# A change to a kernel

A Trainium2 kernel in Tile. Each change is traced through the code before it is run; then its result is given, and at the end why.

## The inputs

From the reference program:

~~~python
D_MODEL = 1024
BATCH = 1
SEQ = 1024
DEPTH = 1
N_MIXERS = 2
N_HYENA_LAYERS = (DEPTH + N_MIXERS - 1) // N_MIXERS
N_NA_LAYERS = DEPTH // N_MIXERS
GRID_W = 64
RMS_EPS = 1e-6
HY_SHORT_CONV = 3
HY_EMB_DIM = 33
HY_N_BANDS = (HY_EMB_DIM - 1) // 2
HY_FILTER_WIDTH = 64
HY_FAST_DECAY_PCT = 0.3
HY_SLOW_DECAY_PCT = 1.5
HY_DECAY_TARGET = 1e-2
NA_HEADS = 16
NA_HEAD_DIM = D_MODEL // NA_HEADS
NA_KH = 8
NA_KW = 16
FFN_HIDDEN = -(-8 * D_MODEL // (3 * 256)) * 256
kernel_name = "hybrid_hyena_natten_encoder"
_drawn_inputs = setup_inputs
def setup_inputs(seed: int = 0) -> dict:
    key = jax.random.key(seed)
    ks = iter(jax.random.split(key, 40))
    nrm = lambda shape, scale: scale * jax.random.normal(next(ks), shape, jnp.float32)
    D, F, NH, NN = D_MODEL, FFN_HIDDEN, N_HYENA_LAYERS, N_NA_LAYERS
    base_decay = jnp.abs(jnp.linspace(math.log(HY_DECAY_TARGET) / HY_SLOW_DECAY_PCT,
                                      math.log(HY_DECAY_TARGET) / HY_FAST_DECAY_PCT, D, dtype=jnp.float32))
    return {
        "x": nrm((BATCH, SEQ, D), 1.0),
        "norm_mix": 1.0 + nrm((DEPTH, D), 0.02),
        "norm_ffn": 1.0 + nrm((DEPTH, D), 0.02),
        "norm_final": 1.0 + nrm((D,), 0.02),
        "hy_w_in": nrm((NH, D, 3 * D), D ** -0.5),
        "hy_b_in": nrm((NH, 3 * D), 0.02),
        "hy_conv_w": nrm((NH, HY_SHORT_CONV, 3 * D), HY_SHORT_CONV ** -0.5),
        "hy_conv_b": nrm((NH, 3 * D), 0.02),
        "hy_f_w1": nrm((NH, HY_EMB_DIM, HY_FILTER_WIDTH), HY_EMB_DIM ** -0.5),
        "hy_f_b1": nrm((NH, HY_FILTER_WIDTH), 0.02),
        "hy_f_w2": nrm((NH, HY_FILTER_WIDTH, HY_FILTER_WIDTH), HY_FILTER_WIDTH ** -0.5),
        "hy_f_b2": nrm((NH, HY_FILTER_WIDTH), 0.02),
        "hy_f_w3": nrm((NH, HY_FILTER_WIDTH, HY_FILTER_WIDTH), HY_FILTER_WIDTH ** -0.5),
        "hy_f_b3": nrm((NH, HY_FILTER_WIDTH), 0.02),
        "hy_f_freq": 1.0 + nrm((NH, HY_FILTER_WIDTH), 0.02),
        "hy_f_wout": nrm((NH, HY_FILTER_WIDTH, 2 * D), HY_FILTER_WIDTH ** -0.5),
        "hy_decay": base_decay * (1.0 + nrm((NH, 2, D), 0.05)),
        "hy_skip": nrm((NH, D), 0.5),
        "hy_w_out": nrm((NH, D, D), D ** -0.5),
        "hy_b_out": nrm((NH, D), 0.02),
        "na_w_qkv": nrm((NN, D, 3 * D), D ** -0.5),
        "na_b_qkv": nrm((NN, 3 * D), 0.02),
        "na_rpb": nrm((NN, NA_HEADS, 2 * NA_KH - 1, 2 * NA_KW - 1), 0.02),
        "na_w_o": nrm((NN, D, D), D ** -0.5),
        "na_b_o": nrm((NN, D), 0.02),
        "ffn_w_gate": nrm((DEPTH, D, F), D ** -0.5),
        "ffn_w_up": nrm((DEPTH, D, F), D ** -0.5),
        "ffn_w_down": nrm((DEPTH, F, D), F ** -0.5),
    }
def setup_inputs(seed=0):
    import zlib
    import numpy as np
    out = dict(_drawn_inputs(seed))
    spreads = {}
    factors = {'norm_mix': 3.148,
     'norm_ffn': 12.898,
     'norm_final': 8.961,
     'hy_b_in': 3.52,
     'hy_conv_b': 3.364,
     'hy_f_b1': 8.0,
     'hy_f_b2': 8.0,
     'hy_f_b3': 8.0,
     'hy_f_freq': 8.0,
     'hy_decay': 3.354,
     'hy_b_out': 22.552}
    for name, (base, spread) in spreads.items():
        noise = np.random.default_rng([zlib.crc32(name.encode()), seed]).standard_normal(out[name].shape)
        drawn = base * np.exp(spread * noise) if base else spread * noise
        out[name] = __import__('jax').numpy.asarray(drawn.astype(out[name].dtype))
    for name, factor in factors.items():
        out[name] = (out[name] * factor).astype(out[name].dtype)
    return out
~~~

## The kernel

This version passes the check below. Parts that the changes do not touch are left out, as marked.

~~~python
from contextlib import ExitStack
import numpy as np
import concourse.bass as bass
import concourse.tile as tile
from concourse import mybir
from concourse.masks import make_identity
from concourse._compat import with_exitstack
F32 = mybir.dt.float32
F32R = mybir.dt.float32r
AF = mybir.ActivationFunctionType
ALU = mybir.AluOpType
AX = mybir.AxisListType
D = 1024
L = 1024
F = 2816
P = 128
NB = 8
TCKW = dict(schedule_with_timeline_sim=True)
POS = (0, 1, 3, 6, 4, 5, 7, 2)
KAPPA = float(np.sqrt(0.5))
EPS = 1e-6
MAGIC = 12582912.0
INV2PI = float(np.float32(1.0 / (2.0 * np.pi)))
PI_IN = float(np.nextafter(np.float32(np.pi), np.float32(0)))
def _two_pi_parts():
    c1 = np.float32(6.28125)
    rest = 2.0 * np.pi - float(c1)
    c2 = np.float32(np.round(rest * 2.0**21) / 2.0**21)
    c3 = np.float32(rest - float(c2))
    return float(c1), float(c2), float(c3)
def constants():
    m = np.arange(P)
    j = np.arange(NB)
    k = np.arange(P)
    n = NB * m[:, None] + j[None, :]
    num = (2 * k + 1)[None, None, :] * n[:, :, None]
    ang = np.pi * (num % 4096) / 2048.0
    c, s = np.cos(ang), np.sin(ang)
    fwd = np.stack([c, -s, s], axis=1).astype(np.float32)
    ct = np.transpose(c, (2, 1, 0)) / 1024.0
    st = np.transpose(s, (2, 1, 0)) / 1024.0
    inv = np.stack([ct, -st], axis=1).astype(np.float32)
    f32 = np.float32
    t = (np.arange(L, dtype=f32) / f32(L - 1)).astype(f32)
    w = (f32(2.0 * np.pi) * np.arange(L, dtype=f32) / f32(L)).astype(f32)
    b0, b1 = f32(1e-4), f32(15.0)
    step = (np.arange(16, dtype=f32) / f32(15)).astype(f32)
    bands = (b0 * (f32(1.0) - step) + b1 * step).astype(f32)
    bands[-1] = b1
    bw = (bands[None, :] * w[:, None]).astype(f32).astype(np.float64)
    feat = np.concatenate([t[:, None], np.cos(bw), -np.sin(bw)], axis=1).astype(f32)
    order = (NB * m[None, :] + j[:, None]).reshape(-1)
    fp = feat[order].T
    feat2 = np.concatenate([fp[:, :512], fp[:, 512:]], axis=0)
    negt = -t[n]
    return {
        "fwd": np.ascontiguousarray(fwd),
        "inv": np.ascontiguousarray(inv),
        "feat": np.ascontiguousarray(feat2),
        "negt": np.ascontiguousarray(negt),
    }
@with_exitstack
def hyena_ffn_kernel(ctx: ExitStack, tc: tile.TileContext, a: dict, out: bass.AP):
    nc = tc.nc
    V, S, G, T = nc.vector, nc.scalar, nc.gpsimd, nc.tensor
    xv = a["x"][0].rearrange("(m j) d -> m j d", j=NB)
    ov = out[0].rearrange("(m j) d -> m j d", j=NB)
    TERMS = ((0, 0), (0, 1), (1, 0))
    sb = ctx.enter_context(tc.tile_pool(name="sb", bufs=1))
    ps = ctx.enter_context(tc.tile_pool(name="ps", bufs=2, space=bass.MemoryType.PSUM))
    def mm_psum(name):
        return ps.tile([P, 1024], F32, tag="mm", name=name)
    def cv_psum(name):
        return ps.tile([P, 1024], F32, tag="cv", name=name)
    def slot(tag, name, shape=(1024,), dt=F32):
        return sb.tile([P, *shape], dt, tag=tag, name=name)
    def small(name, *shape, tag=None, bufs=1, dt=F32):
        return sb.tile([P, *shape], dt, tag=tag or name, name=name, bufs=bufs)
    def load(dst, src):
        return nc.sync.dma_start(dst, src).ins
    def split(hi, lo, src, eng=None):
        S.copy(hi, src)
        (eng or V).tensor_tensor(lo, src, hi.bitcast(F32), ALU.subtract)
    u2 = [
        [slot(f"u{part}{th}", f"u{part}{th}", (NB, 512), F32R) for th in range(2)]
        for part in "hl"
    ]
    def gemm(pt, w, k, first, last, halves=(0, 1)):
        for ti, (wi, ui) in enumerate(TERMS):
            for h in halves:
                T.matmul(
                    pt[:, h * 512 : (h + 1) * 512],
                    w[wi],
                    u2[ui][h][:, k, :],
                    start=first and ti == 0,
                    stop=last and ti == len(TERMS) - 1,
                )
    def split_dma(hi, lo, src):
        S.copy(hi, src)
        S.activation(lo, hi.bitcast(F32), AF.Copy, scale=-1.0)
        G.dma_start(lo.bitcast(F32), src, accum_op=ALU.add)
    def split_y(i, src, eng=None):
        for th in range(2):
            split(u2[0][th][:, i, :], u2[1][th][:, i, :], src[:, th * 512 : (th + 1) * 512], eng)
    ident = small("ident", P)
    make_identity(nc, ident)
    ones = small("ones", 1)
    V.memset(ones, 1.0)
    warm = small("warm", 1)
    S.sqrt(warm, ones)
    def rstd_of(ss, n, nm):
        w = small(nm, 4 * n, tag=f"rs{n}", bufs=2)
        sc, rt, r0, q = (w[:, i * n : (i + 1) * n] for i in range(4))
        V.tensor_scalar(sc, ss, 1.0 / D, EPS, ALU.mult, ALU.add)
        S.sqrt(rt, sc)
        V.reciprocal(r0, rt)
        V.scalar_tensor_tensor(q, sc, -0.5, r0, ALU.mult, ALU.mult)
        V.tensor_tensor(q, q, r0, ALU.mult)
        V.scalar_tensor_tensor(r0, q, 1.5, r0, ALU.add, ALU.mult)
        return r0
    def transpose_in(j, xn):
        pt = cv_psum(f"tp{j}")
        for k in range(NB):
            T.transpose(pt[:, k * P : (k + 1) * P], xn[:, k * P : (k + 1) * P], ident)
        th, js = j // 4, slice(j % 4 * P, (j % 4 + 1) * P)
        split(u2[0][th][:, :, js], u2[1][th][:, :, js], pt.rearrange("p (k m) -> p k m", k=NB))
    def twice(src):
        n, w = src.shape
        return src.rearrange("n (o w) -> n o w", o=1).broadcast_to([n, 2, w])
    c1, c2, c3 = _two_pi_parts()
    w_raw, w_hl = {}, {}
    w_count = [0]
    def w_load(n, tag="wt"):
        wt = slot(tag, f"wt{n}", (NB, P))
        load(wt, a["hy_w_in"][0][:, n * P : (n + 1) * P].rearrange("(k p) c -> p k c", p=P))
        w_raw[n] = wt
    def w_split(n):
        whl = slot(f"whl{w_count[0] % 2}", f"whl{n}", (2, NB, P), F32R)
        w_count[0] += 1
        split_dma(whl[:, 0], whl[:, 1], w_raw.pop(n))
        w_hl[n] = whl[:, 0], whl[:, 1]
    z_psum = {}
    def project(n, ks, halves=(0, 1)):
        if n not in z_psum:
            z_psum[n] = mm_psum(f"z{n}")
        for k in ks:
            gemm(z_psum[n], [x[:, k, :] for x in w_hl[n]], k, k == 0, k == NB - 1, halves)
    cols = small("cols", 120)
    cols2 = small("cols2", 12)
    beta = small("beta", 24)
    edge = small("edge", 24, 2)
    negt = small("negt", NB)
    sums = small("sums", NB)
    fwd01 = slot("fwd01", "fwd01", (2, NB, P))
    fwd = [fwd01[:, 0], fwd01[:, 1], slot("fwd2", "fwd2", (NB, P))]
    inv = slot("inv", "inv", (2, NB, P))
    mc = slot("ct_g", "mc")
    feat, w1, w2 = mc[0:66, 0:512], mc[0:66, 512:640], mc[:, 640:768]
    w3 = mc[:, 768:1024].rearrange("p (h c) -> p h c", h=2)
    rr = slot("ct_d", "rr")
    r1, r2 = rr[0:120, 0:128], rr[0:12, 128:256]
    G.memset(mc[:, 512:1024], 0.0)
    ark = slot("ab_d", "ark", (2, 1024))
    hnn = slot("ab_g", "hnn", (2, 1024))
    gmix = slot("x0", "gmix")
    xs = []
    for jp in range(4):
        xt = slot(("gg0", "gg1", "ss", "cr")[jp], f"xt{jp}", (2, 1024))
        xs += [xt[:, 0], xt[:, 1]]
    def gload(dst, src):
        G.dma_start(dst, src)
    hyena = ExitStack()
    hyena.enter_context(
        tc.manual_schedule(
            engines={
                mybir.EngineType.PE,
                mybir.EngineType.DVE,
                mybir.EngineType.Activation,
                mybir.EngineType.Pool,
                mybir.EngineType.SP,
            }
        )
    )
    load(xs[0], xv[:, 0, :])
    load(gmix, a["norm_mix"].partition_broadcast(P)[:, 0, :])
    load(xs[1], xv[:, 1, :])
    w_load(16)
    load(xs[2], xv[:, 2, :])
    load(xs[3], xv[:, 3, :])
    w_load(8, "hs")
    for q in range(4, 8):
        load(xs[q], xv[:, q, :])
    for i, nm in enumerate(("hy_f_freq", "hy_f_b1", "hy_f_b2", "hy_f_b3")):
        gload(r2[i : i + 1, :].rearrange("n (o w) -> n o w", o=2), twice(a[nm]))
    gload(r2[4:12, :], a["hy_skip"][0].rearrange("(n p) -> n p", p=P))
    gload(feat, a["feat"])
    for h in range(2):
        c = slice(h * 64, (h + 1) * 64)
        gload(w1[h * 33 : (h + 1) * 33, c], a["hy_f_w1"][0])
    def more_small_loads():
        for h in range(2):
            c = slice(h * 64, (h + 1) * 64)
            gload(w2[c, c], a["hy_f_w2"][0])
        for h in range(2):
            c = slice(h * 64, (h + 1) * 64)
            gload(w3[c, h, :].rearrange("n (o w) -> n o w", o=2), twice(a["hy_f_w3"][0]))
        gload(r1[0:24, :], a["hy_b_in"][0].rearrange("(n p) -> n p", p=P))
        gload(r1[24:96, :], a["hy_conv_w"][0].rearrange("w (n p) -> (w n) p", p=P))
        gload(r1[96:120, :], a["hy_conv_b"][0].rearrange("(n p) -> n p", p=P))
        gload(negt, a["negt"])
    xns = {}
    def norm_a(j, eng):
        junk = slot("sT", f"jk{j}")
        S.activation(junk, xs[j], AF.Square, accum_out=sums[:, j : j + 1])
        xn = xns[j] = slot(("s0", "s1", "xz", "vz")[j % 4], f"xn{j}")
        if eng is G:
            G.tensor_tensor(xn, xs[j], gmix, ALU.mult)
        rs = rstd_of(sums[:, j : j + 1], 1, f"ra{j}")
        if eng is G:
            V.tensor_scalar(xn, xn, rs, None, ALU.mult)
        else:
            V.scalar_tensor_tensor(xn, xs[j], rs, gmix, ALU.mult, ALU.mult)
    def norm_b(j):
        transpose_in(j, xns[j])
    def filter_params():
        pc = cv_psum("pc2")
        T.transpose(pc[:, 0:12], r2, ident[0:12, 0:12])
        V.tensor_copy(cols2, pc[:, 0:12])
    def conv_params():
        pc = cv_psum("pc1")
        T.transpose(pc[:, 0:120], r1, ident[0:120, 0:120])
        V.tensor_copy(cols, pc[:, 0:120])
        bi, cw = cols[:, 0:24], [cols[:, 24 + 24 * i : 48 + 24 * i] for i in range(3)]
        V.tensor_tensor(beta, cw[0], cw[1], ALU.add)
        V.tensor_tensor(beta, beta, cw[2], ALU.add)
        V.tensor_tensor(beta, beta, bi, ALU.mult)
        V.tensor_tensor(beta, beta, cols[:, 96:120], ALU.add)
        V.scalar_tensor_tensor(edge[:, :, 0], cw[0], -1.0, bi, ALU.mult, ALU.mult)
        V.scalar_tensor_tensor(edge[:, :, 1], cw[2], -1.0, bi, ALU.mult, ALU.mult)
    mlp_psum = {}
    def mlp_mm(li):
        hin = (feat, hnn[:, 0, 0:512], hnn[:, 1, 0:512])[li]
        pm = mlp_psum[li] = cv_psum(f"pmlp{li}")
        if li < 2:
            T.matmul(pm[:, 0:512], w1 if li == 0 else w2, hin, start=True, stop=True)
        else:
            for h in range(2):
                T.matmul(pm[:, h * 512 : (h + 1) * 512], w3[:, h, :], hin, start=True, stop=True)
    def mlp_angle(li):
        n = 1024 if li == 2 else 512
        ar, kq = ark[:, 0, 0:n], ark[:, 1, 0:n]
        V.tensor_scalar(
            ar, mlp_psum[li][:, 0:n], cols2[:, li + 1 : li + 2], cols2[:, 0:1], ALU.add, ALU.mult
        )
        V.tensor_scalar(kq, ar, INV2PI, MAGIC, ALU.mult, ALU.add)
        V.tensor_scalar(kq, kq, MAGIC, None, ALU.subtract)
        for cc in (c1, c2, c3):
            V.scalar_tensor_tensor(ar, kq, -cc, ar, ALU.mult, ALU.add)
        V.tensor_scalar(ar, ar, PI_IN, -PI_IN, ALU.min, ALU.max)
    def mlp_sin(li):
        n = 1024 if li == 2 else 512
        hn = (hnn[:, 0, 0:512], hnn[:, 1, 0:512], hnn[:, 0, :])[li]
        S.activation(hn, ark[:, 0, 0:n], AF.Sin)
        if li == 2:
            S.copy(hs, hn)
            V.tensor_tensor(hs[64:128], hn[64:128], hs[64:128].bitcast(F32), ALU.subtract)
    yd = ctx.enter_context(tc.tile_pool(name="yd", bufs=1, space=bass.MemoryType.DRAM))
    xb = yd.tile([P, NB, 1024], F32, tag="xb", name="xb")
    ydram = [yd.tile([P, 1024], F32, tag=f"yd{i}", name=f"yd{i}") for i in range(NB - 2)]
    def weights_of(n):
        return (cols[:, 24 + 24 * i + n : 25 + 24 * i + n] for i in range(3))
    def conv_base(z, n):
        _, w1_, _ = weights_of(n)
        S.activation(z, z_psum[n], AF.Identity, bias=beta[:, n : n + 1], scale=w1_)
    def conv_rest(z, n):
        w0, _, w2_ = weights_of(n)
        pt = z_psum.pop(n)
        for o, i, w in (
            (z[:, 128:1024], pt[:, 0:896], w0),
            (z[:, 0:896], pt[:, 128:1024], w2_),
            (z[:, 1:128], pt[:, 896:1023], w0),
# ... lines 282 to 287 left out
    def tap_buf():
        if not tap_bufs:
            two = slot("gg0", "taps", (2, 1024))
            tap_bufs.extend([two[:, 0], two[:, 1], slot("ct_g", "tap2")])
        n_tap[0] += 1
        return tap_bufs[(n_tap[0] - 1) % 3]
    second = {}
    def conv_dma(z, n):
        w0, _, w2_ = weights_of(n)
        pt = z_psum.pop(n)
        ta, tb = tap_buf(), tap_buf()
        S.activation(ta[:, 128:1024], pt[:, 0:896], AF.Copy, scale=w0)
        S.activation(ta[:, 1:128], pt[:, 896:1023], AF.Copy, scale=w0)
        S.copy(ta[:, 0:1], edge[:, n, 0:1])
        G.dma_start(z, ta, accum_op=ALU.add)
        S.activation(tb[:, 0:896], pt[:, 128:1024], AF.Copy, scale=w2_)
        S.activation(tb[:, 896:1023], pt[:, 1:128], AF.Copy, scale=w2_)
        S.copy(tb[:, 1023:1024], edge[:, n, 1:2])
        second[n] = z, tb
    def second_tap(n):
        z, tb = second.pop(n)
        G.dma_start(z, tb, accum_op=ALU.add)
    def ab_tiles(tag, nm):
        ab = slot(tag, nm + "ab", (2, 2, 4, P))
        return ab[:, 0], ab[:, 1]
    def butterfly(av, bv, o, nm, packed=False):
        a23 = av[:, :, 3:1:-1] if packed else av[:, :, 2:4]
        b3 = 2 if packed else 3
        b2 = 3 if packed else 2
        om, op_ = (ALU.add, ALU.subtract) if packed else (ALU.subtract, ALU.add)
        of = o.rearrange("p r q c -> p (r q) c")
        af = av.rearrange("p r q c -> p (r q) c")
        bf = bv.rearrange("p r q c -> p (r q) c")
        ct = slot("ct_d", nm + "ct", (8, P))
        cc = ct[:, 0:4].rearrange("p (r q) c -> p r q c", r=2)
        uu, vv = ct[:, 4:6], ct[:, 6:8]
        d0, d1 = (3, 2) if packed else (2, 3)
        d1s = av[:, ::-1, d1]
        b2s = bv[:, ::-1, b2]
        steps = [
            (cc, av[:, :, 0:2], a23, ALU.add),
            (a23, av[:, :, 0:2], a23, ALU.subtract),
            (uu, bv[:, :, 1], bv[:, :, b3], om),
            (vv, bv[:, :, 1], bv[:, :, b3], op_),
            (o[:, :, 0], cc[:, :, 0], cc[:, :, 1], ALU.add),
            (o[:, :, 4], cc[:, :, 0], cc[:, :, 1], ALU.subtract),
            (of[:, 3:16:12], av[:, :, d0], d1s, ALU.add),
            (of[:, 7:12:4], av[:, :, d0], d1s, ALU.subtract),
            (af[:, 0:6:5], bv[:, :, 0], b2s, ALU.add),
            (af[:, 1:5:3], bv[:, :, 0], b2s, ALU.subtract),
# ... lines 338 to 340 left out
        for n, (dst, x, y, op) in enumerate(steps):
            V.tensor_tensor(dst, x, y, op)
            yield n
        for q, kap in ((1, KAPPA), (5, -KAPPA)):
            V.scalar_tensor_tensor(
                o[:, :, q : q + 2], bv[:, :, 0:2], kap, av[:, :, 0:2], ALU.mult, ALU.add
            )
    def run(steps, n=None):
        for x in steps:
            if x == n:
                return
    def first_level(pt, av, bv, r):
        ar, br = (t[:, r].rearrange("p j c -> p (j c)") for t in (av, bv))
        S.copy(br, pt[:, 512:1024])
        V.tensor_tensor(ar, pt[:, 0:512], br, ALU.add)
        V.tensor_tensor(br, pt[:, 0:512], br, ALU.subtract)
    F_, Z_ = {}, {}
    class Filter:
        def __init__(f, i):
# ... lines 360 to 367 left out
            F_[i] = f
        def windows(f):
            i = f.i
            f.fwh = small(f"fwh{i}", 2, P, tag="fwh", bufs=2, dt=F32R)
            f.fwl = small(f"fwl{i}", 2, P, tag="fwl", bufs=2, dt=F32R)
            split(f.fwh, f.fwl, f.fw)
            S.activation(f.dc, f.dc, AF.Abs)
            f.hw = slot("hw", f"hw{i}", (NB, 2, P))
            for j in range(NB):
                S.activation(f.hw[:, j], f.dc, AF.Exp, scale=negt[:, j : j + 1])
# ... lines 378 to 388 left out
        def taps(f):
            for hf in range(2):
                hv = f.hw[:, 4 * hf : 4 * hf + 4].rearrange("p j h c -> p (j h c)")
                V.tensor_tensor(hv, f.ph[hf], hv, ALU.mult)
            V.memset(f.hw[0:1, 0, 1, :], 0.0)
# ... lines 394 to 403 left out
        def first(f, r):
            if r == 0:
                f.av, f.bv = ab_tiles("ab_g", f"g{f.i}")
            first_level(f.pg[r], f.av, f.bv, r)
        def butterfly(f):
            f.gg = slot("gg1", f"gg{f.i}", (2, NB, P))
            return butterfly(f.av, f.bv, f.gg, f"g{f.i}")
        def absolute(f):
            f.hv = f.hw.rearrange("p j h c -> p (j h c)")
            S.activation(f.hv, f.hv, AF.Abs)
        def norm(f):
            f.l1 = l1s[:, f.i % 2]
            for n in (1024, 512, 256):
                V.tensor_tensor(f.hv[:, 0:n], f.hv[:, 0:n], f.hv[:, n : 2 * n], ALU.add)
            V.tensor_tensor(f.l1, f.hv[:, 0:128], f.hv[:, 128:256], ALU.add)
# ... lines 419 to 422 left out
    def x1_base(b):
        z = blocks[b]
        z.xz = slot("xz", f"xz{b}")
        conv_base(z.xz, 8 + b)
    def x1_rest(b):
        conv_rest(blocks[b].xz, 8 + b)
    def v_conv(b):
        z = blocks[b]
        z.vz = slot("vz", f"vz{b}")
        conv_base(z.vz, 16 + b)
        conv_dma(z.vz, 16 + b)
    def x0_conv(b, last=False):
        z = blocks[b]
        z.x0 = slot("vz" if last else "x0", f"x0{b}")
        conv_base(z.x0, b)
        if last:
            conv_rest(z.x0, b)
        else:
            conv_dma(z.x0, b)
    def signal(b):
        z = blocks[b]
        z.s = slot(f"s{b % 2}", f"sig{b}")
        V.tensor_tensor(z.s, z.vz, z.xz, ALU.mult)
    def turn_signal(b):
        z = blocks[b]
        z.pst = cv_psum(f"pst{b}")
        for j in range(NB):
            T.transpose(z.pst[:, j * P : (j + 1) * P], z.s[:, j * P : (j + 1) * P], ident)
    def turned_signal(b):
        z = blocks[b]
        z.sT = slot("sT", f"sT{b}", (NB, P))
        S.copy(z.sT.rearrange("p j c -> p (j c)"), z.pst)
    def forward_mm(b):
        z = blocks[b]
        z.pp = []
        for r in range(2):
            pt = cv_psum(f"pp{b}_{r}")
            for j in range(NB):
                T.matmul(
                    pt[:, j * P : (j + 1) * P], fwd[r][:, j, :], z.sT[:, j, :], start=True, stop=True
                )
            z.pp.append(pt)
    def forward_first(b, r):
        z = blocks[b]
        if r == 0:
            z.av, z.bv = ab_tiles("ab_d", f"s{b}")
        first_level(z.pp[r], z.av, z.bv, r)
    def forward_rest(b):
        z = blocks[b]
        z.ss = slot("ss", f"ss{b}", (2, NB, P))
        return butterfly(z.av, z.bv, z.ss, f"s{b}")
    def pointwise(b):
        z, gg = blocks[b], F_[b].gg
        z.cr = slot("cr", f"cr{b}", (2, NB, P))
        V.tensor_tensor(z.cr, z.ss[:, 0:1].broadcast_to([P, 2, NB, P]), gg[:, ::-1], ALU.mult)
        V.tensor_tensor(z.ss[:, 0], z.ss[:, 1], gg[:, 0], ALU.mult)
        V.scalar_tensor_tensor(z.ss[:, 1], z.ss[:, 1], -1.0, gg[:, 1], ALU.mult, ALU.mult)
        V.tensor_tensor(z.cr, z.cr, z.ss, ALU.add)
    def inverse(b):
        z = blocks[b]
        av, bv = ab_tiles("ab_d", f"y{b}")
        V.tensor_tensor(av, z.cr[:, :, 0:4], z.cr[:, :, 4:8], ALU.add)
        V.tensor_tensor(bv, z.cr[:, :, 0:4], z.cr[:, :, 4:8], ALU.subtract)
        z.vv = slot("cr", f"vv{b}", (2, NB, P))
        run(butterfly(av, bv, z.vv, f"y{b}", packed=True))
    def inverse_mm(b):
        z = blocks[b]
        z.pn = cv_psum(f"pn{b}")
        T.matmul(z.pn[:, 0:1], F_[b].l1, ones, start=True, stop=True)
        z.py = cv_psum(f"py{b}")
        for j in range(NB):
            o = z.py[:, j * P : (j + 1) * P]
            T.matmul(o, z.vv[:, 1, POS[j], :], inv[:, 0, j, :], start=True, stop=False)
            T.matmul(o, z.vv[:, 0, POS[j], :], inv[:, 1, j, :], start=False, stop=True)
    def skip_scale(b):
        s = blocks[b].s
        S.activation(s, s, AF.Copy, scale=cols2[:, 4 + b : 5 + b])
    def finish(b):
        z = blocks[b]
        rn = small(f"rn{b}", 1, tag="rn", bufs=2)
        V.reciprocal(rn, z.pn[:, 0:1])
        V.scalar_tensor_tensor(z.s, z.py, rn, z.s, ALU.mult, ALU.add)
    def gate(b):
        z = blocks[b]
        V.tensor_tensor(z.s, z.s, z.x0, ALU.mult)
        if b < NB - 2:
            load(ydram[b], z.s)
        else:
            split_y(b, z.s)
    def x_plus_bias(j):
        load(xb[:, j], xv[:, j, :])
    def add_bias(j):
        G.dma_start(xb[:, j], a["hy_b_out"].partition_broadcast(P)[:, 0, :], accum_op=ALU.add)
    norm_a(0, V)
    norm_a(1, G)
    more_small_loads()
    norm_b(0)
    norm_a(2, V)
    norm_b(1)
    filter_params()
    mlp_mm(0)
    norm_a(3, G)
    norm_b(2)
    w_split(16)
    mlp_angle(0)
    norm_b(3)
    w_split(8)
    project(16, range(0, 4), (0,))
    norm_a(4, V)
    norm_a(5, G)
    norm_b(4)
    project(16, range(4, 8), (0,))
    for i in range(3):
        load(fwd[i], a["fwd"][:, i])
    Filter(0)
    w_load(17)
    norm_a(6, V)
    norm_b(5)
    project(8, range(0, 4), (0,))
    norm_a(7, G)
    mlp_sin(0)
    norm_b(6)
    mlp_mm(1)
    mlp_angle(1)
    project(8, range(4, 8), (0,))
    norm_b(7)
    mlp_sin(1)
    mlp_mm(2)
    conv_params()
    project(16, range(NB), (1,))
    hs = slot("hs", "hs", dt=F32R)
    F_[0].windows()
    mlp_angle(2)
    w_split(17)
    load(inv, a["inv"])
    w_load(0)
    v_conv(0)
    mlp_sin(2)
    project(8, range(NB), (1,))
    second_tap(16)
    def period(b):
        nxt = b + 1 < NB
        f = F_[b]
        f.taps_mm()
        x1_base(b)
        f.taps()
        early, late = (17 + b, b) if nxt else (b, None)
        project(early, (0, 1))
        if b > 0:
            second_tap(b - 1)
        if nxt:
            w_split(b)
            w_load(9 + b)
        x1_rest(b)
        signal(b)
# ... lines 578 to 581 left out
        turned_signal(b)
        project(early, (2,))
        f.absolute()
        steps = f.butterfly()
        run(steps, 4)
        forward_mm(b)
        forward_first(b, 0)
        forward_first(b, 1)
        project(early, range(3, NB))
        run(steps)
        f.norm()
        if b > 0:
            skip_scale(b - 1)
            inverse_mm(b - 1)
        if nxt:
            w_split(9 + b)
            if 1 <= b <= 4:
                x_plus_bias(2 * b - 2)
                x_plus_bias(2 * b - 1)
            Filter(b + 1)
            v_conv(b + 1)
            project(b, range(NB))
        run(forward_rest(b))
        if b > 0:
            finish(b - 1)
        if nxt:
            n2 = 18 + b if b + 2 < NB else b + 1
            w_load(n2)
            F_[b + 1].windows()
            second_tap(17 + b)
        pointwise(b)
# ... lines 613 to 615 left out
        if nxt:
            w_split(n2)
            if 1 <= b <= 4:
                add_bias(2 * b - 2)
                add_bias(2 * b - 1)
            if b + 2 < NB:
                w_load(b + 1)
            x0_conv(b)
            project(9 + b, range(NB))
    for b in range(NB - 1):
        period(b)
    hyena.close()
    period(NB - 1)
    x0_conv(NB - 1, True)
    skip_scale(NB - 1)
    wo = a["hy_w_out"][0].rearrange("(k p) d -> p k d", p=P)
# ... lines 632 to 634 left out
    def load_wo(h, q):
        raw = slot(("wt", ("xz", "whl1")[h])[raw_count[0] % 2], f"wo{h}{q}", (2, 512))
        raw_count[0] += 1
        load(raw, wo[:, 2 * q : 2 * q + 2, h * 512 : (h + 1) * 512])
        hl = slot(wo_slots[h][q], f"wohl{h}{q}", (2, 2, 512), F32R)
        (split if h == 0 and q == 0 else split_dma)(hl[:, 0], hl[:, 1], raw)
        wos[h].append((hl[:, 0], hl[:, 1]))
    def reload_y(k):
        yr = slot(("hs", "ct_g", "fwd2", "sT", "hs", "ct_g")[k], f"yr{k}")
        load(yr, ydram[k])
        if k in (0, 1):
            split_y(k, yr)
        else:
            for th in range(2):
                split_dma(u2[0][th][:, k, :], u2[1][th][:, k, :], yr[:, th * 512 : (th + 1) * 512])
    PAIRS = [(j, j + 4) for j in range(4)]
# ... lines 651 to 675 left out
    NF = F // P
    NP = NF // 2
    HD = [yd.tile([P, NP, 512], F32, tag=f"hd{i}", name=f"hd{i}") for i in range(7)]
    X1D = [yd.tile([P, 1024], F32, tag=f"xd{j}", name=f"xd{j}") for j in range(NB)]
    wg, wu, wd = a["ffn_w_gate"][0], a["ffn_w_up"][0], a["ffn_w_down"][0]
    def store(dst, src):
        G.dma_start(dst, src)
    def out_mm(o, h, j, k):
        th, m = divmod(j, 4)
        for ti, (yi, wi) in enumerate(TERMS):
            T.matmul(
                o,
                u2[yi][th][:, k, m * P : (m + 1) * P],
                wos[h][k // 2][wi][:, k % 2, :],
                start=(k == 0 and ti == 0),
                stop=(k == NB - 1 and ti == len(TERMS) - 1),
            )
    sq2a = small("sq2", NB, 2)
    sq2 = [sq2a[:, j] for j in range(NB)]
    def x1_half(j, h, o):
        c = slice(h * 512, (h + 1) * 512)
        V.tensor_tensor(x1[j][:, c], x1[j][:, c], o, ALU.add)
        S.activation(
            slot("junk", f"jq{j}{h}", (512,)), x1[j][:, c], AF.Square, accum_out=sq2[j][:, h : h + 1]
        )
        load(X1D[j][:, c], x1[j][:, c])
# ... lines 702 to 709 left out
    def t_op(nm, hi_tag, lo_tags):
        hi = slot(hi_tag, f"{nm}h", (4, 512), F32R)
        if len(lo_tags) == 1:
            lo = [slot(lo_tags[0], f"{nm}l", (4, 512), F32R)]
        else:
            lo = [slot(t, f"{nm}l{i}", (2, 512), F32R) for i, t in enumerate(lo_tags)]
        tops[nm] = (hi, lo)
# ... lines 717 to 728 left out
    def turned(j):
        pt = cv_psum(f"tp{j}")
        for k in range(NB):
            T.transpose(pt[:, k * P : (k + 1) * P], x1[j][:, k * P : (k + 1) * P], ident)
        return pt.rearrange("p (k m) -> p k m", k=NB)
    def cols_of(m):
        return slice(m * P, (m + 1) * P)
    def top_left(m, pt):
        ms = cols_of(m)
        S.copy(u2[0][0][:, :, ms], pt)
        S.copy(x1[m].rearrange("p (k m) -> p k m", k=NB), pt)
        V.tensor_tensor(u2[1][0][:, :, ms], pt, u2[0][0][:, :, ms].bitcast(F32), ALU.subtract)
    def top_sums(m, pt):
# ... lines 742 to 749 left out
        b12, b22 = pt[:, 0:4], pt[:, 4:8]
        def part(nm, src, eng):
            hi, lo = tops[nm]
            S.copy(hi[:, :, ms], src)
            n = 4 // len(lo)
            for x, l in enumerate(lo):
                ks = slice(x * n, (x + 1) * n)
                eng.tensor_tensor(l[:, :, ms], src[:, ks], hi[:, ks, ms].bitcast(F32), ALU.subtract)
        def first():
            S.copy(t3, b12)
            V.tensor_tensor(t1, b12, left[:, 0], ALU.subtract)
# ... lines 761 to 770 left out
    def b_op(nm):
        if nm in tops:
            hi, lo = tops[nm]
            n = 4 // len(lo)
            return lambda k: (hi[:, k, :], lo[k // n][:, k % n, :])
        th, k0 = {"B11": (0, 0), "B21": (0, 4), "B22": (1, 4), "T4": (1, 0)}[nm]
        return lambda k: (u2[0][th][:, k0 + k, :], u2[1][th][:, k0 + k, :])
    OPS = ("sT", "fwd2", "vz", "s1", "xz")
    RAW = ("x0", "ct_g", "s0", "ct_d")
    n_op, n_raw, n_unit = [0], [0], [0]
    def w_op(nm, src):
        t = slot(OPS[n_op[0] % len(OPS)], nm, (2, 4, P), F32R)
        n_op[0] += 1
        split(t[:, 0], t[:, 1], src)
        return t
    class Unit:
# ... lines 787 to 801 left out
        def begin(u):
            n = n_unit[0] % 2
            n_unit[0] += 1
            u.s = slot(("ab_d", "ss")[n], f"{u.nm}s", (4, 4, P))
            u.uu = slot(("gg1", "hw")[n], f"{u.nm}u", (3, 512))
            ab, u.dc = mm_psum(f"{u.nm}ab"), cv_psum(f"{u.nm}dc")
            u.pa, u.pb, u.pd, u.pc = ab[:, 0:512], ab[:, 512:1024], u.dc[:, 0:512], u.dc[:, 512:1024]
        def product(u, pt, x, src, bn, first, t=None):
            t = w_op(f"{u.nm}{x}", src) if t is None else t
            b = b_op(bn)
            for k in range(4):
                for ti, (wi, ui) in enumerate(TERMS):
# ... lines 814 to 820 left out
                    )
        def p1(u, t=None):
            u.product(u.pa, "a", u.a11, "B11", True, t)
        def p1_out(u):
            S.copy(u.uu[:, 0], u.pa)
        def p2(u, t=None):
            u.product(u.pa, "b", u.a12, "B21", False, t)
        def sums(u, eng):
            eng.tensor_tensor(u.s[:, 0], u.a21, u.a22, ALU.add)
            eng.tensor_tensor(u.s[:, 1], u.s[:, 0], u.a11, ALU.subtract)
        def sum3(u):
            V.tensor_tensor(u.s[:, 2], u.a11, u.a21, ALU.subtract)
        def sum4(u):
            V.tensor_tensor(u.s[:, 3], u.a12, u.s[:, 1], ALU.subtract)
# ... lines 835 to 843 left out
        def end(u, out, early=False):
            if not early:
                u.sum4()
            V.tensor_tensor(out[:, 2], u.uu[:, 2], u.pd, ALU.add)
            u.product(u.pc, "d", u.a22, "T4", False)
            u.product(u.pd, "c", u.s[:, 3], "B22", False)
            u2b = u.uu[:, 1:2].broadcast_to([P, 2, 512])
            V.tensor_tensor(out[:, 0:2], u2b, u.dc.rearrange("p (q c) -> p q c", q=2), ALU.add)
    def w_early(t, src, eng=G):
        split(t[:, 0], t[:, 1], src, eng)
        return t
    seq = (0, 4, 1, 5, 2, 3, 6, 7)
    turns = {}
    def turn(j):
        turns[j] = turned(j)
    def post(j):
        if j < 4:
            top_left(j, turns[j])
        else:
            for f in top_sums(j % 4, turns[j]):
                f()
# ... lines 865 to 915 left out
    held = []
    def pair(i, ug=None, uu_=None):
        put = store if i < NP - 1 else lambda *x: held.append(x)
        g = slot("inv", f"g{i}", (4, 512))
# ... lines 920 to 970 left out
    def load_quad(x, i):
        f, d = divmod(x, 2)
        load(wds[i][:, x], wd[i * 256 + f * P : i * 256 + (f + 1) * P, d * 512 : (d + 1) * 512])
    y1t = slot("ul1", "y1t", (4, 1024))
    y1 = [y1t[:, j] for j in range(4)]
    def load_y1(r, c):
        for q in range(4):
            j, cs = 4 * r + q, slice(c * 512, (c + 1) * 512)
            load(y1[j][:, cs], X1D[j][:, cs])
# ... lines 980 to 989 left out
    SETS = (
# ... lines 991 to 995 left out
    HRAW = ("hs", "wt", "sT", "fwd2")
    n_b = [0]
    BATCH = [(i, min(2, NP - i)) for i in range(0, NP, 2)]
    def hi_lo(tags, nm):
        if len(tags) == 1:
            t = slot(tags[0], nm, (2, 2, 512), F32R)
            return t[:, 0], t[:, 1]
        return tuple(slot(t, nm + t, (2, 512), F32R) for t in tags)
# ... lines 1004 to 1026 left out
    def product2(nm, banks, hx, wsrc, fresh, done, held=0):
        late = len(BATCH) - held
        for bi, (i, n) in enumerate(BATCH[:late]):
            ho, wo_ = operands(nm, hx, wsrc, i, n)
            for q in range(4):
                mms(banks[q], ho, wo_, q, n, fresh, bi == 0, bi == len(BATCH) - 1)
        rest = [(operands(nm, hx, wsrc, i, n), n) for i, n in BATCH[late:]]
        for q in range(4):
            for x, ((ho, wo_), n) in enumerate(rest):
                mms(banks[q], ho, wo_, q, n, fresh, False, x == len(rest) - 1)
            done(q)
    def four(fn, nm):
        ts = [fn(f"{nm}{x}") for x in range(2)]
        return [ts[q // 2][:, q % 2 * 512 : (q % 2 + 1) * 512] for q in range(4)]
    def add(dst, x, y):
        V.tensor_tensor(dst, x, y, ALU.add)
    def into(banks, r, c, then=None):
        def done(q):
            d = y1[4 * r + q][:, c * 512 : (c + 1) * 512]
            add(d, d, banks[q])
            if then:
                then(q)
        return done
    def wq(x):
        return lambda i: wds[i][:, x]
    def less(dst, x, y):
        def src(i):
            w = wds[i]
            V.tensor_tensor(w[:, dst], w[:, x], w[:, y], ALU.subtract)
            return w[:, dst]
        return src
    sqs = small("sqs", 8)
    def square(j, c, e):
        S.activation(
            slot("junk", f"jf{j}{c}", (512,)), y1[j][:, c * 512 : (c + 1) * 512], AF.Square, accum_out=e
        )
    def right(j):
        e, d = sqs[:, j : j + 1], y1[j][:, 512:1024]
        square(j, 1, e)
        V.tensor_scalar(e, e, 1.0 / D, EPS, ALU.mult, ALU.add)
        V.tensor_tensor(d, d, gfin[:, 512:1024], ALU.mult)
    def scale(j):
        w = small(f"rf{j}", 5, tag="rsf", bufs=2)
        e, sc, rt, r0, q = (w[:, i : i + 1] for i in range(5))
        square(j, 0, e)
        V.scalar_tensor_tensor(sc, e, 1.0 / D, sqs[:, j : j + 1], ALU.mult, ALU.add)
        S.sqrt(rt, sc)
        V.reciprocal(r0, rt)
        V.scalar_tensor_tensor(q, sc, -0.5, r0, ALU.mult, ALU.mult)
        V.tensor_tensor(q, q, r0, ALU.mult)
        V.scalar_tensor_tensor(r0, q, 1.5, r0, ALU.add, ALU.mult)
        a, b = y1[j][:, 0:512], y1[j][:, 512:1024]
        V.scalar_tensor_tensor(a, a, r0, gfin[:, 0:512], ALU.mult, ALU.mult)
        load(ov[:, j, 0:512], a)
        S.activation(b, b, AF.Copy, scale=r0)
        load(ov[:, j, 512:1024], b)
    bx = four(mm_psum, "bx")
    product2("p1", bx, 0, wq(B11), True, into(bx, 0, 0))
    y1 += [slot(t, f"y1{4 + j}") for j, t in enumerate(("x0", "ct_g", "s0", "ct_d"))]
    for i in range(NP):
        load_quad(B22, i)
        if i == 3:
            load_y1(1, 1)
    load_y1(0, 1)
    gfin = slot("vz", "gfin")
    load(gfin, a["norm_final"].partition_broadcast(P))
    for i in range(NP):
        load_quad(B21, i)
    load_y1(1, 0)
    by = four(cv_psum, "by")
    product2("p5", by, 4, less(B12, B12, B11), True, into(by, 1, 1))
    product2("p6", bx, 5, less(B12, B22, B12), False, into(bx, 0, 1))
    product2("p3", by, 2, wq(B22), False, into(by, 0, 1, right))
    product2("p7", bx, 6, less(B11, B12, B11), False, into(bx, 1, 1, lambda q: right(4 + q)))
    by = four(cv_psum, "bz")
    product2("p2", by, 1, wq(B21), True, into(by, 0, 0, scale))
    product2("p4", bx, 3, less(B21, B21, B12), False, into(bx, 1, 0, lambda q: scale(4 + q)), 3)
_INS = [
    "x", "norm_mix", "norm_ffn", "norm_final", "hy_w_in", "hy_b_in", "hy_conv_w", "hy_conv_b",
    "hy_f_w1", "hy_f_b1", "hy_f_w2", "hy_f_b2", "hy_f_w3", "hy_f_b3", "hy_f_freq", "hy_f_wout",
    "hy_decay", "hy_skip", "hy_w_out", "hy_b_out", "ffn_w_gate", "ffn_w_up", "ffn_w_down",
]
def kernel(**inputs):
    import concourse.bacc as _bacc
    from concourse.bass_utils import run_bass_kernel_spmd as _run
    nc = _bacc.Bacc("TRN2", target_bir_lowering=False, num_devices=1)
    arrays, args = {}, {}
    data = {n: np.ascontiguousarray(inputs[n]) for n in _INS}
    data.update(constants())
    for name, arr in data.items():
        key = f"in_{name}_dram"
        arrays[key] = arr
        args[name] = nc.dram_tensor(
            key, arr.shape, mybir.dt.from_np(arr.dtype), kind="ExternalInput"
        ).ap()
    out = nc.dram_tensor("out_0_dram", (1, L, D), F32, kind="ExternalOutput").ap()
    with tile.TileContext(nc, **TCKW) as tc:
        hyena_ffn_kernel(tc, args, out)
    r = _run(nc, [arrays], core_ids=[0])
    return r.results[0]["out_0_dram"]
~~~

## The check

Each version is built for the chip and then run in the instruction-level simulator with its race detector on. The run must end, and the outputs must be finite and agree with the reference within bounds. A version can fail by a data race, a semaphore race, a deadlock, NaN or inf, wrong values, a read of memory that it has not written, or a refusal by the build. The simulator fills memory that was never written with NaN and refuses most reads of bytes that still belong to an earlier tile. Tile gives a tile its slot at its first write; tiles of one tag take their slots in the order in which the code first writes them, while other ready work may be reordered; a deadlock over slots is found when the kernel is built.

## Change 1, to the kernel above

~~~diff
--- before.py
+++ after.py
@@ -59,6 +59,39 @@
         "feat": np.ascontiguousarray(feat2),
         "negt": np.ascontiguousarray(negt),
     }
+def packed(inputs, const):
+    def diag2(w):
+        n, c = w.shape
+        o = np.zeros((2 * n, 2 * c), np.float32)
+        o[:n, :c] = w
+        o[n:, c:] = w
+        return o
+    def columns(v, n):
+        return np.asarray(v).reshape(n, P).T
+    i = {k: np.asarray(v)[0] for k, v in inputs.items() if k.startswith("hy_")}
+    both = np.zeros((P, 2, P), np.float32)
+    for h in range(2):
+        for o in range(2):
+            for n in range(64):
+                both[h * 64 + n, h, o * 64 + n] = 1.0
+    vec = [np.tile(np.asarray(inputs[k]).reshape(64), 2)[:, None] for k in
+           ("hy_f_freq", "hy_f_b1", "hy_f_b2", "hy_f_b3")]
+    return {
+        "layer1": np.concatenate([const["feat"], diag2(i["hy_f_w1"])], axis=1),
+        "layers": np.concatenate([diag2(i["hy_f_w2"]), diag2(i["hy_f_w3"])], axis=1),
+        "both": both.reshape(P, 2 * P),
+        "columns": np.concatenate(
+            vec
+            + [
+                columns(i["hy_skip"], NB),
+                columns(i["hy_b_in"], 24),
+                columns(i["hy_conv_w"], 72),
+                columns(i["hy_conv_b"], 24),
+                const["negt"],
+            ],
+            axis=1,
+        ),
+    }
 @with_exitstack
 def hyena_ffn_kernel(ctx: ExitStack, tc: tile.TileContext, a: dict, out: bass.AP):
     nc = tc.nc
@@ -118,15 +151,6 @@
         V.tensor_tensor(q, q, r0, ALU.mult)
         V.scalar_tensor_tensor(r0, q, 1.5, r0, ALU.add, ALU.mult)
         return r0
-    def transpose_in(j, xn):
-        pt = cv_psum(f"tp{j}")
-        for k in range(NB):
-            T.transpose(pt[:, k * P : (k + 1) * P], xn[:, k * P : (k + 1) * P], ident)
-        th, js = j // 4, slice(j % 4 * P, (j % 4 + 1) * P)
-        split(u2[0][th][:, :, js], u2[1][th][:, :, js], pt.rearrange("p (k m) -> p k m", k=NB))
-    def twice(src):
-        n, w = src.shape
-        return src.rearrange("n (o w) -> n o w", o=1).broadcast_to([n, 2, w])
     c1, c2, c3 = _two_pi_parts()
     w_raw, w_hl = {}, {}
     w_count = [0]
@@ -145,21 +169,18 @@
             z_psum[n] = mm_psum(f"z{n}")
         for k in ks:
             gemm(z_psum[n], [x[:, k, :] for x in w_hl[n]], k, k == 0, k == NB - 1, halves)
-    cols = small("cols", 120)
-    cols2 = small("cols2", 12)
+    cp = small("cp", 140)
+    cols2, cols, negt = cp[:, 0:12], cp[:, 12:132], cp[:, 132:140]
     beta = small("beta", 24)
     edge = small("edge", 24, 2)
-    negt = small("negt", NB)
     sums = small("sums", NB)
     fwd01 = slot("fwd01", "fwd01", (2, NB, P))
     fwd = [fwd01[:, 0], fwd01[:, 1], slot("fwd2", "fwd2", (NB, P))]
     inv = slot("inv", "inv", (2, NB, P))
     mc = slot("ct_g", "mc")
-    feat, w1, w2 = mc[0:66, 0:512], mc[0:66, 512:640], mc[:, 640:768]
-    w3 = mc[:, 768:1024].rearrange("p (h c) -> p h c", h=2)
-    rr = slot("ct_d", "rr")
-    r1, r2 = rr[0:120, 0:128], rr[0:12, 128:256]
-    G.memset(mc[:, 512:1024], 0.0)
+    feat, w1 = mc[0:66, 0:512], mc[0:66, 512:640]
+    w2, w3 = mc[:, 640:768], mc[:, 768:896]
+    both = slot("ct_d", "both", (2, P))
     ark = slot("ab_d", "ark", (2, 1024))
     hnn = slot("ab_g", "hnn", (2, 1024))
     gmix = slot("x0", "gmix")
@@ -167,8 +188,6 @@
     for jp in range(4):
         xt = slot(("gg0", "gg1", "ss", "cr")[jp], f"xt{jp}", (2, 1024))
         xs += [xt[:, 0], xt[:, 1]]
-    def gload(dst, src):
-        G.dma_start(dst, src)
     hyena = ExitStack()
     hyena.enter_context(
         tc.manual_schedule(
@@ -181,55 +200,42 @@
             }
         )
     )
+    S.dma_start(mc[0:66, 0:640], a["layer1"])
+    S.dma_start(cp, a["columns"])
+    S.dma_start(mc[:, 640:896], a["layers"])
     load(xs[0], xv[:, 0, :])
     load(gmix, a["norm_mix"].partition_broadcast(P)[:, 0, :])
     load(xs[1], xv[:, 1, :])
+    load(xs[2], xv[:, 2, :])
     w_load(16)
-    load(xs[2], xv[:, 2, :])
     load(xs[3], xv[:, 3, :])
+    load(xs[4], xv[:, 4, :])
     w_load(8, "hs")
-    for q in range(4, 8):
+    for q in range(5, 8):
         load(xs[q], xv[:, q, :])
-    for i, nm in enumerate(("hy_f_freq", "hy_f_b1", "hy_f_b2", "hy_f_b3")):
-        gload(r2[i : i + 1, :].rearrange("n (o w) -> n o w", o=2), twice(a[nm]))
-    gload(r2[4:12, :], a["hy_skip"][0].rearrange("(n p) -> n p", p=P))
-    gload(feat, a["feat"])
-    for h in range(2):
-        c = slice(h * 64, (h + 1) * 64)
-        gload(w1[h * 33 : (h + 1) * 33, c], a["hy_f_w1"][0])
-    def more_small_loads():
-        for h in range(2):
-            c = slice(h * 64, (h + 1) * 64)
-            gload(w2[c, c], a["hy_f_w2"][0])
-        for h in range(2):
-            c = slice(h * 64, (h + 1) * 64)
-            gload(w3[c, h, :].rearrange("n (o w) -> n o w", o=2), twice(a["hy_f_w3"][0]))
-        gload(r1[0:24, :], a["hy_b_in"][0].rearrange("(n p) -> n p", p=P))
-        gload(r1[24:96, :], a["hy_conv_w"][0].rearrange("w (n p) -> (w n) p", p=P))
-        gload(r1[96:120, :], a["hy_conv_b"][0].rearrange("(n p) -> n p", p=P))
-        gload(negt, a["negt"])
-    xns = {}
-    def norm_a(j, eng):
-        junk = slot("sT", f"jk{j}")
-        S.activation(junk, xs[j], AF.Square, accum_out=sums[:, j : j + 1])
+    xns, tps = {}, {}
+    def square(j):
+        S.activation(slot("sT", f"jk{j}"), xs[j], AF.Square, accum_out=sums[:, j : j + 1])
+    rs = {}
+    def rstd(j, n=1):
+        r = rstd_of(sums[:, j : j + n], n, f"ra{j}")
+        for q in range(n):
+            rs[j + q] = r[:, q : q + 1]
+    def scaled(j):
         xn = xns[j] = slot(("s0", "s1", "xz", "vz")[j % 4], f"xn{j}")
-        if eng is G:
-            G.tensor_tensor(xn, xs[j], gmix, ALU.mult)
-        rs = rstd_of(sums[:, j : j + 1], 1, f"ra{j}")
-        if eng is G:
-            V.tensor_scalar(xn, xn, rs, None, ALU.mult)
-        else:
-            V.scalar_tensor_tensor(xn, xs[j], rs, gmix, ALU.mult, ALU.mult)
-    def norm_b(j):
-        transpose_in(j, xns[j])
-    def filter_params():
-        pc = cv_psum("pc2")
-        T.transpose(pc[:, 0:12], r2, ident[0:12, 0:12])
-        V.tensor_copy(cols2, pc[:, 0:12])
+        V.scalar_tensor_tensor(xn, xs[j], rs[j], gmix, ALU.mult, ALU.mult)
+    def turn_in(j):
+        pt = cv_psum(f"tp{j}")
+        for k in range(NB):
+            T.transpose(pt[:, k * P : (k + 1) * P], xns[j][:, k * P : (k + 1) * P], ident)
+        tps[j] = pt.rearrange("p (k m) -> p k m", k=NB)
+    def u_of(part, j):
+        return u2[part][j // 4][:, :, j % 4 * P : (j % 4 + 1) * P]
+    def u_high(j):
+        S.copy(u_of(0, j), tps[j])
+    def u_low(j):
+        V.tensor_tensor(u_of(1, j), tps[j], u_of(0, j).bitcast(F32), ALU.subtract)
     def conv_params():
-        pc = cv_psum("pc1")
-        T.transpose(pc[:, 0:120], r1, ident[0:120, 0:120])
-        V.tensor_copy(cols, pc[:, 0:120])
         bi, cw = cols[:, 0:24], [cols[:, 24 + 24 * i : 48 + 24 * i] for i in range(3)]
         V.tensor_tensor(beta, cw[0], cw[1], ALU.add)
         V.tensor_tensor(beta, beta, cw[2], ALU.add)
@@ -238,32 +244,53 @@
         V.scalar_tensor_tensor(edge[:, :, 0], cw[0], -1.0, bi, ALU.mult, ALU.mult)
         V.scalar_tensor_tensor(edge[:, :, 1], cw[2], -1.0, bi, ALU.mult, ALU.mult)
     mlp_psum = {}
+    def half(t, li):
+        return t[:, li // 2, li % 2 * 512 : (li % 2 + 1) * 512]
     def mlp_mm(li):
-        hin = (feat, hnn[:, 0, 0:512], hnn[:, 1, 0:512])[li]
         pm = mlp_psum[li] = cv_psum(f"pmlp{li}")
-        if li < 2:
-            T.matmul(pm[:, 0:512], w1 if li == 0 else w2, hin, start=True, stop=True)
-        else:
-            for h in range(2):
-                T.matmul(pm[:, h * 512 : (h + 1) * 512], w3[:, h, :], hin, start=True, stop=True)
+        T.matmul(
+            pm[:, 0:512],
+            (w1, w2, w3)[li],
+            feat if li == 0 else half(hnn, li - 1),
+            start=True,
+            stop=True,
+        )
     def mlp_angle(li):
-        n = 1024 if li == 2 else 512
-        ar, kq = ark[:, 0, 0:n], ark[:, 1, 0:n]
+        ar, kq = half(ark, li), half(ark, 3)
         V.tensor_scalar(
-            ar, mlp_psum[li][:, 0:n], cols2[:, li + 1 : li + 2], cols2[:, 0:1], ALU.add, ALU.mult
+            ar, mlp_psum[li][:, 0:512], cols2[:, li + 1 : li + 2], cols2[:, 0:1], ALU.add, ALU.mult
         )
         V.tensor_scalar(kq, ar, INV2PI, MAGIC, ALU.mult, ALU.add)
         V.tensor_scalar(kq, kq, MAGIC, None, ALU.subtract)
-        for cc in (c1, c2, c3):
+        yield 0
+        for n, cc in enumerate((c1, c2, c3)):
             V.scalar_tensor_tensor(ar, kq, -cc, ar, ALU.mult, ALU.add)
+            yield n + 1
         V.tensor_scalar(ar, ar, PI_IN, -PI_IN, ALU.min, ALU.max)
     def mlp_sin(li):
-        n = 1024 if li == 2 else 512
-        hn = (hnn[:, 0, 0:512], hnn[:, 1, 0:512], hnn[:, 0, :])[li]
-        S.activation(hn, ark[:, 0, 0:n], AF.Sin)
-        if li == 2:
-            S.copy(hs, hn)
-            V.tensor_tensor(hs[64:128], hn[64:128], hs[64:128].bitcast(F32), ALU.subtract)
+        S.activation(half(hnn, li), half(ark, li), AF.Sin)
+    def both_mm():
+        pm = mlp_psum[3] = cv_psum("pboth")
+        for h in range(2):
+            T.matmul(pm[:, h * 512 : (h + 1) * 512], both[:, h], half(hnn, 2), start=True, stop=True)
+    def hs_parts():
+        for h in range(2):
+            c = slice(h * 512, (h + 1) * 512)
+            pm = mlp_psum[3][:, c]
+            S.copy(hs[:, c], pm)
+            V.tensor_tensor(hs[64:128, c], pm[64:128], hs[64:128, c].bitcast(F32), ALU.subtract)
+    def piece(n, lo, hi, ti):
+        if n not in z_psum:
+            z_psum[n] = mm_psum(f"z{n}")
+        wi, ui = TERMS[ti]
+        for k in range(NB):
+            T.matmul(
+                z_psum[n][:, lo:hi],
+                w_hl[n][wi][:, k, :],
+                u2[ui][lo // 512][:, k, lo % 512 : (hi - 1) % 512 + 1],
+                start=k == 0 and ti == 0,
+                stop=k == NB - 1 and ti == len(TERMS) - 1,
+            )
     yd = ctx.enter_context(tc.tile_pool(name="yd", bufs=1, space=bass.MemoryType.DRAM))
     xb = yd.tile([P, NB, 1024], F32, tag="xb", name="xb")
     ydram = [yd.tile([P, 1024], F32, tag=f"yd{i}", name=f"yd{i}") for i in range(NB - 2)]
@@ -513,52 +540,93 @@
         load(xb[:, j], xv[:, j, :])
     def add_bias(j):
         G.dma_start(xb[:, j], a["hy_b_out"].partition_broadcast(P)[:, 0, :], accum_op=ALU.add)
-    norm_a(0, V)
-    norm_a(1, G)
-    more_small_loads()
-    norm_b(0)
-    norm_a(2, V)
-    norm_b(1)
-    filter_params()
     mlp_mm(0)
-    norm_a(3, G)
-    norm_b(2)
+    angles = [mlp_angle(li) for li in range(3)]
+    run(angles[0], 0)
+    square(0)
+    rstd(0)
+    scaled(0)
+    run(angles[0], 1)
+    square(1)
+    rstd(1)
+    scaled(1)
+    turn_in(0)
+    square(2)
+    u_high(0)
+    rstd(2)
+    turn_in(1)
+    scaled(2)
     w_split(16)
-    mlp_angle(0)
-    norm_b(3)
+    u_low(0)
+    u_high(1)
+    square(3)
+    u_low(1)
+    turn_in(2)
+    piece(16, 0, 256, 0)
+    rstd(3)
+    scaled(3)
+    u_high(2)
+    turn_in(3)
+    u_low(2)
+    piece(16, 0, 256, 1)
     w_split(8)
-    project(16, range(0, 4), (0,))
-    norm_a(4, V)
-    norm_a(5, G)
-    norm_b(4)
-    project(16, range(4, 8), (0,))
+    u_high(3)
+    run(angles[0], 2)
+    run(angles[0], 3)
+    run(angles[0])
+    u_low(3)
+    piece(16, 0, 256, 2)
+    for ti in range(3):
+        piece(16, 256, 512, ti)
+    Filter(0)
     for i in range(3):
         load(fwd[i], a["fwd"][:, i])
-    Filter(0)
+    load(both, a["both"])
     w_load(17)
-    norm_a(6, V)
-    norm_b(5)
-    project(8, range(0, 4), (0,))
-    norm_a(7, G)
+    load(inv, a["inv"])
+    square(4)
+    square(5)
+    rstd(4, 2)
+    scaled(4)
+    turn_in(4)
+    project(8, range(0, 3), (0,))
+    square(6)
+    u_high(4)
+    scaled(5)
+    u_low(4)
+    square(7)
+    turn_in(5)
+    u_high(5)
+    rstd(6, 2)
     mlp_sin(0)
-    norm_b(6)
+    scaled(6)
+    u_low(5)
+    project(8, range(3, 6), (0,))
+    turn_in(6)
     mlp_mm(1)
-    mlp_angle(1)
-    project(8, range(4, 8), (0,))
-    norm_b(7)
+    u_high(6)
+    scaled(7)
+    u_low(6)
+    turn_in(7)
+    u_high(7)
+    u_low(7)
+    project(8, range(6, 8), (0,))
+    run(angles[1])
+    F_[0].windows()
+    w_split(17)
+    w_load(0)
+    project(16, range(NB), (1,))
     mlp_sin(1)
     mlp_mm(2)
     conv_params()
-    project(16, range(NB), (1,))
+    v_conv(0)
+    run(angles[2])
+    mlp_sin(2)
+    project(8, range(0, 6), (1,))
     hs = slot("hs", "hs", dt=F32R)
-    F_[0].windows()
-    mlp_angle(2)
-    w_split(17)
-    load(inv, a["inv"])
-    w_load(0)
-    v_conv(0)
-    mlp_sin(2)
-    project(8, range(NB), (1,))
+    both_mm()
+    hs_parts()
+    project(8, range(6, 8), (1,))
     second_tap(16)
     def period(b):
         nxt = b + 1 < NB
@@ -1102,9 +1170,8 @@
     product2("p2", by, 1, wq(B21), True, into(by, 0, 0, scale))
     product2("p4", bx, 3, less(B21, B21, B12), False, into(bx, 1, 0, lambda q: scale(4 + q)), 3)
 _INS = [
-    "x", "norm_mix", "norm_ffn", "norm_final", "hy_w_in", "hy_b_in", "hy_conv_w", "hy_conv_b",
-    "hy_f_w1", "hy_f_b1", "hy_f_w2", "hy_f_b2", "hy_f_w3", "hy_f_b3", "hy_f_freq", "hy_f_wout",
-    "hy_decay", "hy_skip", "hy_w_out", "hy_b_out", "ffn_w_gate", "ffn_w_up", "ffn_w_down",
+    "x", "norm_mix", "norm_ffn", "norm_final", "hy_w_in", "hy_f_wout", "hy_decay", "hy_w_out",
+    "hy_b_out", "ffn_w_gate", "ffn_w_up", "ffn_w_down",
 ]
 def kernel(**inputs):
     import concourse.bacc as _bacc
@@ -1112,7 +1179,9 @@
     nc = _bacc.Bacc("TRN2", target_bir_lowering=False, num_devices=1)
     arrays, args = {}, {}
     data = {n: np.ascontiguousarray(inputs[n]) for n in _INS}
-    data.update(constants())
+    const = constants()
+    data.update({n: const[n] for n in ("fwd", "inv")})
+    data.update({n: np.ascontiguousarray(v, dtype=np.float32) for n, v in packed(inputs, const).items()})
     for name, arr in data.items():
         key = f"in_{name}_dram"
         arrays[key] = arr
~~~

### Trace

1. The hunks in order.
   - `packed` builds `layer1`, `layers`, `both` and `columns` on the host.
   - `transpose_in` and `twice` go.
   - `cols`, `cols2` and `negt` become views of one `cp` tile. The `mc` memset and `rr` go. `both` takes tag `ct_d`.
   - Small loads become three DMAs on `S`, and the `x` loads are reordered.
   - `norm_a` and `norm_b` split into `square`, `rstd`, `scaled`, `turn_in`, `u_high`, `u_low`.
   - `mlp_angle` becomes a generator on quarters of `ark`. `both_mm`, `hs_parts` and `piece` are new.
   - The prologue order changes (tags `cv`, `mm`, `sT`, `s0`, `s1`, `xz`, `vz`, `wt`, `whl0`, `hs`).
   - `_INS` shrinks and `kernel` adds the packed arrays.

2. Host shapes. `const["feat"]` is (66, 512) and `diag2(hy_f_w1)` is (66, 128), so `layer1` is (66, 640), matching `mc[0:66, 0:640]`. `layers` is (128, 256), matching `mc[:, 640:896]`. `columns` is 4 + 8 + 24 + 72 + 24 + 8 = 140 wide, which is `cp`. Columns 0:12 hold freq, b1, b2, b3 and eight skips. Columns 12:132 hold b_in at 0:24, conv_w at 24:96 with index w*24+n, and conv_b at 96:120. These are the indices `conv_params` and `weights_of` use. Columns 132:140 are `negt`.

3. Are the removed memset and transposes still needed? The zeros off the diagonal now arrive from `diag2`, so `w1`, `w2` and `w3` are fully written before use. `mc[:, 896:1024]` is unwritten and has no printed reader. `cp` has its one writer, `S.dma_start(cp, a["columns"])`, before every read.

4. `load(both, a["both"])`: the tile is [128, 2, 128] and the DRAM array is [128, 256]. Both sides name 32768 elements, in the same order per partition, so the bytes land as `both[:, h]` expects. Whether the builder wants equal shapes is not shown; the Trainium skill does not say. This stays an open risk for the build, with no printed line that refuses it.

5. Generator stepping. `run(angles[0], 0)` executes the bias, scale and rounding and stops at `yield 0`. `run(.., 1)`, `2` and `3` each do one of c1, c2, c3. `run(angles[0])` does the clamp, because no yielded value equals `None`. The list keeps each generator alive after `return`. `kq` is `ark[:, 1, 512:1024]`, and angles 1 and 2 start only after angle 0 ends, so it is not overwritten. The angle outputs use quarters 0, 1 and 2.

6. MLP values. Layer 0 has K = 66 and puts half h on partitions h*64 to h*64+63, and the next two layers keep that through block-diagonal weights. `both[h*64+n, h, o*64+n] = 1` makes output partition o*64+n of half h equal `hnn` partition h*64+n. That is the duplicated layout the old `w3` made. `hs_parts` then writes the rounded value everywhere and the remainder on partitions 64 to 127. Its operands start at 64 in PSUM and in SBUF. One PSUM input per VectorE instruction is within the Trainium skill's PSUM rule.

7. `piece` on `z16`. First trip: `lo=0, hi=256`, k = 0 with ti = 0 carries `start`. The column slice is `0 : 255 % 512 + 1` = 0:256. For `hi=512` it is 256:512. Could the second group's `start` harm the first? The Trainium skill's PSUM page says the flag clears bits of the whole bank, not data. The 0:256 group has run ti = 0, 1, 2 before the 256:512 group begins on in-order matmuls, so nothing accumulates there afterwards. Half 1 lies in the other bank.

8. Operands of `piece`. ti = 0 and 1 for 0:256 need high and low parts of j = 0 and 1: `u_high(0)`, `u_low(0)`, `u_high(1)`, `u_low(1)` all precede. Columns 256:512 need j = 2 and 3, and `u_low(3)` is before them. `w_split(16)` comes before the first piece. `project(8, ..., (0,))` runs 0:3, 3:6, 6:8 and half 1 runs 0:6, 6:8, so all eight k appear once.

9. `cv` slots, A and B: pmlp0 A, tp0 B, tp1 A, tp2 B, tp3 A, tp4 B, tp5 A, tp6 B, pmlp1 A, tp7 B, pmlp2 B, pboth A. tp1 needs pmlp0 read, which `run(angles[0], 0)` does earlier. Middle trip: tp4 needs `u_high(2)` and `u_low(2)`, both earlier. tp7 needs tp6 freed by `u_low(6)`, which precedes `turn_in(7)`; pmlp1 may stay live. pmlp2 takes the slot freed by `u_low(7)`, pboth the one freed by `run(angles[1])`, both earlier. No wait points forward in the code.

10. SBUF slots. `scaled(4)` takes `s0` after `turn_in(0)`, and `scaled(7)` takes `vz` after `turn_in(3)`. `v_conv(0)` takes `vz` and `gg0` after `turn_in(7)` and after the reads of xs[0] and xs[1]. Tag `hs` holds wt8, read by `w_split(8)` well before `hs_parts`. `ct_d` passes from `both` to the first butterfly scratch, in `period(0)`. The `rs2` tiles ra4 and ra6 have two buffers. SBUF growth is tens of bytes.

11. `whl0`. `w_count` gives 16 → whl0, 8 → whl1, 17 → whl0. Now `w_split(17)` stands before `project(16, range(NB), (1,))`, which still reads whl16. Is that a cycle? whl17's first write on `S` must wait for that matmul group. PE reaches it after `turn_in(7)` and `project(8, range(6, 8), (0,))`. Its inputs are `u_high(7)`, `u_low(7)` and whl16, all from `S`, `V` and `G` work ahead of `w_split(17)`.

12. Continuing: what PE issues before that group is `mlp_mm(1)`, which needs `mlp_sin(0)`, also ahead on `S`. V's `run(angles[1])` and `windows` need nothing from `S` behind `w_split(17)`. `mlp_sin(1)` and `mlp_mm(2)` come after on both queues. So `S` stalls, PE proceeds, whl16 is released and `S` continues. `load` for `w_load(0)` waits behind the split and holds nothing PE needs first. This closes provided the scheduler lets PE go on while `S` waits, which per-engine order permits. `project` reads the `w_hl[16]` entry, and `w_split(17)` sets only `w_hl[17]`.

13. Names. `square(j)` is rebound later by `square(j, c, e)`, after its eight calls. `hs` is now bound after `F_[0].windows()`. The printed `windows` lines use `fw`, `dc` and `negt`, not `hs`. The lines after its `Exp` loop, with `__init__`, `spectrum_mm` and `taps_mm`, are left out. The printed uses of the dropped inputs are all removed.

14. SP queue: the x loads, wt16 and wt8 need only free slots. `w_load(17)` waits for `w_split(16)`, whose sources are already queued. The `fwd` loads precede it and `inv` follows, read first in `inverse_mm`.

15. Weighing. Values, PSUM groups and slot turns close. The riskiest new access is `w_split(17)` ahead of the last reader of whl16, closed by PE reaching `project(16, range(NB), (1,))` without anything from `S` behind the split. The shape difference in `load(both, a["both"])` is the other doubt. The forecast is that the version passes.

Verdict before the run: it passes the check (chance of passing: 72 in 100).

### Result

The version passed the check. It also gave the right result on a Trainium2 chip.

## Why change 1 passed

A near version deadlocked:

~~~text
DeadlockException: Deadlock detected!
Tile kq2_459 (needed by I-461, InstTensorScalarPtr from kernel.py::263) is waiting for a slot of tag 'hw' of pool 'sb' (bufs=1); all of that tag's slots are held by hw0_400.
Tile wt9_541 (needed by I-542, InstDMACopy from kernel.py::113) is waiting for a slot of tag 'wt' of pool 'sb' (bufs=1); all of that tag's slots are held by wt0_413.
If the tiles on a line above must be live at the same time, raise bufs= for their tag or give some of them another tag.
  line 1192, in kernel: with tile.TileContext(nc, **TCKW) as tc:
~~~

From that version to this one:

~~~diff
--- before.py
+++ after.py
@@ -257,5 +257,5 @@
         )
     def mlp_angle(li):
-        ar, kq = half(ark, li), slot("hw", f"kq{li}", (512,))
+        ar, kq = half(ark, li), half(ark, 3)
         V.tensor_scalar(
             ar, mlp_psum[li][:, 0:512], cols2[:, li + 1 : li + 2], cols2[:, 0:1], ALU.add, ALU.mult
~~~

The tight place is the scratch of the third sine argument. `F_[0].windows()` first writes `hw0`, tag `hw`, one buffer, before `run(angles[2])`. `hw0` is still needed by `f.taps()` and later `f.norm()` in period 0. The taps depend, through the left-out `taps_mm`, likely on `hs`, which comes from `mlp_sin(2)`, `both_mm` and `hs_parts`. So `hw0` cannot be freed before angle 2 has run.

The near version put that scratch in `slot("hw", f"kq{li}", (512,))`. `kq0` and `kq1` come before `windows()` and get the slot. `kq2` comes after it, and the message names exactly that wait: `kq2_459` for tag `hw`, held by `hw0_400`. The second line, `wt9_541` held by `wt0_413`, is likely a consequence: `w_split(0)`, which frees `wt0`, stands in period 0 behind the stalled work.

Here `half(ark, 3)` is `ark[:, 1, 512:1024]`, part of a tile already held, so angle 2 asks for no slot. The arguments take quarters 0, 1 and 2, so the scratch overwrites none of them, and the three angles use it in turn on VectorE. The next `ab_d` tile is taken by `forward_first(0, 0)`, after `mlp_sin(2)` has read `ark`. The rule comes from the message and the check's slot rule: a one-buffer tag cannot serve a tile whose completion the holder awaits.

The trace in hindsight. The forecast was right. Step 5 decided the point nearest the real risk: it placed `kq` in the last quarter of `ark` and kept it apart from the arguments. It did not say that this takes no slot, nor follow `ab_d` to `forward_first`, nor set `windows()` against angle 2. Steps 11 and 12 closed a different real slot risk, `whl0`.
Step 9's slots recount correctly for the printed `cv` tiles, with anything `Filter(0)` takes unseen. Steps 13 and 14 lean on left-out parts of `Filter`.
The result settles step 4's doubt: the builder accepts `load(both, a["both"])` with [128, 2, 128] against [128, 256]. It also settles the `whl0` order.

To carry over. When prologue work is reordered around the first write of a one-buffer tile, check each scratch tile written after it: if the holder's last reader depends on that scratch, it must not share the holder's tag, and a free part of a tile already held avoids the wait.
